# A change to a kernel

A Trainium2 kernel in Tile. Each change is traced through the code before it is run; then its result is given, and at the end why.

## The inputs

From the reference program:

~~~python
D_MODEL = 1024
BATCH = 1
SEQ = 1024
DEPTH = 2
N_HEADS = 16
N_KV_GROUPS = 2
HEADS_PER_GROUP = N_HEADS // N_KV_GROUPS
HEAD_DIM = 64
N_KV_PARTS = 6
N_BRANCH = 3
L_CMP = 32
STRIDE_CMP = 16
L_SLC = 64
N_SEL = 16
WINDOW = 512
Q_CHUNK = 64
CONV_WIDTH = 31
FFN_HIDDEN = -(-(8 * D_MODEL) // (3 * 256)) * 256
EPS = 1e-6
NEG = -1e30
FORCE = 1e9
kernel_name = "yoco_conformer_conv_nsa_hybrid"
_drawn_inputs = setup_inputs
def setup_inputs(seed: int = 0) -> dict:
    key = jax.random.key(seed)
    ks = jax.random.split(key, 32)
    n_a = DEPTH // 2
    n_b = DEPTH - n_a
    D, F = D_MODEL, FFN_HIDDEN
    f32 = jnp.float32
    def w(k, shape, fan_in):
        return jax.random.normal(k, shape, f32) * fan_in ** -0.5
    def gain(k, shape):
        return 1.0 + 0.05 * jax.random.normal(k, shape, f32)
    def bias(k, shape):
        return 0.02 * jax.random.normal(k, shape, f32)
    return {
        "x": jax.random.normal(ks[0], (BATCH, SEQ, D), f32),
        "a_norm": gain(ks[1], (n_a, D)),
        "a_pw1_w": w(ks[2], (n_a, D, 2 * D), D),
        "a_pw1_b": bias(ks[3], (n_a, 2 * D)),
        "a_dw_w": w(ks[4], (n_a, CONV_WIDTH, D), CONV_WIDTH),
        "a_dw_b": bias(ks[5], (n_a, D)),
        "a_ln_g": gain(ks[6], (n_a, D)),
        "a_ln_b": bias(ks[7], (n_a, D)),
        "a_pw2_w": w(ks[8], (n_a, D, D), D),
        "a_pw2_b": bias(ks[9], (n_a, D)),
        "kv_norm": gain(ks[10], (D,)),
        "w_kv": w(ks[11], (D, N_KV_PARTS * N_KV_GROUPS * HEAD_DIM), D),
        "cmp_pos_k": 0.1 * jax.random.normal(ks[12], (L_CMP, HEAD_DIM), f32),
        "cmp_pos_v": 0.1 * jax.random.normal(ks[13], (L_CMP, HEAD_DIM), f32),
        "phi_k_w1": w(ks[14], (L_CMP * HEAD_DIM, HEAD_DIM), L_CMP * HEAD_DIM),
        "phi_k_w2": w(ks[15], (HEAD_DIM, HEAD_DIM), HEAD_DIM),
        "phi_v_w1": w(ks[16], (L_CMP * HEAD_DIM, HEAD_DIM), L_CMP * HEAD_DIM),
        "phi_v_w2": w(ks[17], (HEAD_DIM, HEAD_DIM), HEAD_DIM),
        "b_norm": gain(ks[18], (n_b, D)),
        "b_w_in": w(ks[19], (n_b, D, N_HEADS * HEAD_DIM + N_BRANCH * N_HEADS), D),
        "b_w_out": w(ks[20], (n_b, N_HEADS * HEAD_DIM, D), N_HEADS * HEAD_DIM),
        "ffn_norm": gain(ks[21], (DEPTH, D)),
        "ffn_w_in": w(ks[22], (DEPTH, D, 2 * F), D),
        "ffn_w_out": w(ks[23], (DEPTH, F, D), F),
        "final_norm": gain(ks[24], (D,)),
    }
def setup_inputs(seed=0):
    import zlib
    import numpy as np
    out = dict(_drawn_inputs(seed))
    spreads = {}
    factors = {'a_pw1_b': 3.679,
     'a_ln_b': 4.191,
     'kv_norm': 3.473,
     'cmp_pos_k': 8.0,
     'b_norm': 6.032,
     'cmp_pos_v': 4.911}
    for name, (base, spread) in spreads.items():
        noise = np.random.default_rng([zlib.crc32(name.encode()), seed]).standard_normal(out[name].shape)
        drawn = base * np.exp(spread * noise) if base else spread * noise
        out[name] = __import__('jax').numpy.asarray(drawn.astype(out[name].dtype))
    for name, factor in factors.items():
        out[name] = (out[name] * factor).astype(out[name].dtype)
    return out
~~~

## The kernel

This version passes the check below. Parts that the changes do not touch are left out, as marked.

~~~python
from contextlib import ExitStack
import concourse.bass as bass
import concourse.tile as tile
from concourse import mybir
from concourse.masks import make_identity
import concourse._compat as _compat
def _quiet(msg, *args, **kwargs):
    pass
_compat.warn_once_per_call_stack = _quiet
try:
    bass.log.warn_once_per_call_stack = _quiet
except Exception:
# ... lines 13 to 16 left out
OP = mybir.AluOpType
D = 1024
S = 1024
KT = 8
NC = 2
T = 512
NH = 16
HG = 8
DH = 64
CW = 31
FH = 2816
FT = FH // 128
# ... lines 29 to 34 left out
V_ANORM, V_PW1B, V_DWB, V_LNG, V_LNB, V_PW2B, V_KVN, V_BN, V_FN0, V_FN1, V_FIN = (
    0, 8, 24, 32, 40, 48, 56, 64, 72, 80, 88)
V_DW = 96
V_POSK = V_DW + 8 * CW
V_POSV = V_POSK + LC
NVEC = V_POSV + LC
BT_WIN = S
BT_CMP = S + 640
BT_W = S + 640 + 120
CUTS = {(0, 0): (4, 8, 12, 16, 19), (0, 1): (4, 8, 12, 15, 18),
        (1, 0): (4, 8, 12, 15, 18), (1, 1): (4, 8, 12, 16, 19)}
PARTS = {k: list(zip((0,) + v, v + (FT,))) for k, v in CUTS.items()}
RSTD1 = 5.0
# ... lines 48 to 53 stand in the diff
TAPS = (9, 4), (10, 0)
TAPS_END = (5, 6)
SLOPE = [2.0 ** (-8.0 * (h + 1) / NH) for h in range(NH)]
RAWH = LC - 16
MM = 0.216
HOLD = 4
RATE0 = 1.0
RATE1 = 0.5
LATE = 4.0
ATT0 = 121.0
ATT1 = 262.0
I32 = mybir.dt.int32
RSQRT0 = 1597463007.0
PP = 4
YE = 23
WX = 3
NREG = 3
FIN0 = 60.0
H = T // 2
# ... lines 73 to 77 left out
class Net:
    def __init__(self, tc, x, vec, pw1, pw2, wkv, wq, wg, wo, fin0, fin1, fout0, fout1,
                 phi1, phi2, out):
        self.tc, self.nc = tc, tc.nc
        self.x, self.vec_d, self.pw1, self.pw2 = x, vec, pw1, pw2
        self.wkv, self.wq, self.wg, self.wo = wkv, wq, wg, wo
        self.fin, self.fout = (fin0, fin1), (fout0, fout1)
        self.phi1, self.phi2, self.out = phi1, phi2, out
    def pool(self, name, bufs=1, space=None, side="left"):
        kw = {"name": name, "bufs": bufs}
        if space is not None:
            kw["space"] = space
        else:
            kw["side"] = side
            kw["reuse_waits"] = "tile"
        cm = self.tc.tile_pool(**kw)
        return cm, cm.__enter__()
    def close(self, cm):
        cm.__exit__(None, None, None)
    def mm3(self, ps, w, y, kts):
        nc = self.nc
        wh, wl = w
        n = len(kts)
        for a, k in enumerate(kts):
            yh, yl = y[k]
            for b, (x, y_) in enumerate(((wh, yh), (wh, yl), (wl, yh))):
                nc.tensor.matmul(ps, x[:, a, :], y_, start=a + b == 0,
                                 stop=a == n - 1 and b == 2)
                if self.sides:
                    self.sides.pop(0)()
            if a == 2:
                off, self.off = self.off, []
                for f in off:
                    f()
            yield 3 * MM
    def wload(self, src, kt, cols=128, lo="pool", ring=None):
        nc = self.nc
        if ring is None:
            wr = self.W.tile([128, 8, 128], F32, name="wr", tag="wr", bufs=2)
            wh = self.W.tile([128, 8, 128], F32R, name="wh", tag="wh", bufs=self.wbufs)
            wl = self.W.tile([128, 8, 128], F32R, name="wl", tag="wl", bufs=self.wbufs)
        else:
            wr = self.endp.tile([128, 8, 128], F32, name="wr", tag="wx", bufs=WX)
            wh, wl = [self.endp.tile([128, kt, 128], F32R, name="we", tag="y", bufs=YE)
                      for _ in range(2)]
        nc.sync.dma_start(wr[:, :kt, :cols], src)
        nc.scalar.activation(wh[:, :kt, :cols], wr[:, :kt, :cols], AF.Copy)
        e = nc.gpsimd if lo == "pool" else nc.vector
        e.tensor_tensor(wl[:, :kt, :cols], wr[:, :kt, :cols],
                        wh[:, :kt, :cols].bitcast(F32), OP.subtract)
        return wh[:, :, :cols], wl[:, :, :cols]
    def tmp(self, name, dt=F32):
        return self.tp.tile([128, T], dt, name=name, tag="a", bufs=self.tbufs)
    def mm_ps(self):
        return self.pmm.tile([128, T], F32, name="mm", tag="mm", bufs=self.mbufs)
    def split(self, src, lo="dve"):
        nc = self.nc
        yh = self.yp.tile([128, T], F32R, name="yh", tag="y", bufs=self.ybufs)
        yl = self.yp.tile([128, T], F32R, name="yl", tag="y", bufs=self.ybufs)
        nc.scalar.activation(yh, src, AF.Copy)
        e = nc.gpsimd if lo == "pool" else nc.vector
        self.last = e.tensor_tensor(yl, src, yh.bitcast(F32), OP.subtract)
        return yh, yl
    def sumsq(self, c, k, src, eng, pool=None):
        nc = self.nc
        if k == 0:
            self.acc[c] = self.cp.tile([128, T], F32, name="acc", tag="acc", bufs=2)
            nc.scalar.activation(self.acc[c], src, AF.Square)
        else:
            sq = pool.tile([128, T], F32, name="sq", tag="b") if pool else self.tmp("sq")
            nc.scalar.activation(sq, src, AF.Square)
            eng.tensor_tensor(self.acc[c], self.acc[c], sq, OP.add)
    def rstd_parts(self, tiles):
        nc = self.nc
        ps = self.mm_ps()
        n = 4 * len(tiles)
        def part(i):
# ... lines 155 to 159 left out
        return [lambda i=i: part(i) for i in range(n)]
# ... lines 161 to 168 left out
    def spread(self):
        ps = self.mm_ps()[:, :self.dg.shape[1]]
        self.nc.tensor.matmul(ps, self.ones, self.dg, start=True, stop=True)
        return ps
    def rstd_spread(self, c):
        nc = self.nc
        ps = self.spread()
        r = self.cp.tile([128, T], F32, name="rs", tag="rs", bufs=2)
        nc.scalar.activation(r, ps, AF.Copy)
        self.rs[c] = r
    def rstd(self, c, fill=None, tiles=None, time=RSTD):
        self.sides.extend(self.rstd_parts(tiles or [self.acc[c]]))
        while self.sides and self.go(fill, 0.1):
# ... lines 182 to 184 left out
        self.go(fill, time)
        self.rstd_spread(c)
    def rsqrt(self, total):
# ... lines 188 to 191 left out
        nc.vector.tensor_scalar(v, total, 1.0 / D, EPS, OP.mult, OP.add)
        nc.vector.tensor_scalar(r.bitcast(I32), v.bitcast(I32), -0.5, RSQRT0, OP.mult, OP.add)
        stt = nc.vector.scalar_tensor_tensor
        a = 0.375 ** 0.5
        stt(t, r, a, r, OP.mult, OP.mult)
        nc.vector.tensor_tensor(t, t, v, OP.mult)
        stt(t, t, -1.25 / a, t, OP.add, OP.mult)
        stt(r, t, 1.875, r, OP.add, OP.mult)
        stt(t, r, -0.5, r, OP.mult, OP.mult)
        nc.vector.tensor_tensor(t, t, v, OP.mult)
        stt(r, t, 1.5, r, OP.add, OP.mult)
        return r
    def norm_y(self, c, vcol, split=None):
        nc = self.nc
        y = []
        for k in range(KT):
            t = self.tmp("yt")
            nc.vector.scalar_tensor_tensor(t, self.h[c][k], self.vec[:, vcol + k:vcol + k + 1],
                                           self.rs[c], OP.mult, OP.mult)
            y.append(split(t, k) if split else self.split(t))
        return y
    def blocks7(self, c):
        nc = self.nc
        self.y7 = y = []
        for k in range(KT // 2):
            t = []
            for a in (k, k + KT // 2):
                t.append(self.tmp("yt"))
                yh, yl = self.y[c][a]
                self.later(nc.vector.tensor_tensor(t[-1], yh.bitcast(F32), yl.bitcast(F32),
                                                   OP.add))
            y.append(self.blocks(*t, self.y[c][k], self.y[c][k + KT // 2]))
# ... lines 224 to 231 left out
    def conv_tile(self, c, j):
        nc = self.nc
        u = self.u[c][j]
        dw = lambda w: self.vec[:, V_DW + j * CW + w:V_DW + j * CW + w + 1]
# ... lines 236 to 240 left out
        later(nc.scalar.activation(zb, u[:, 0:T], AF.Identity,
                                   bias=self.vec[:, V_DWB + j:V_DWB + j + 1], scale=dw(0)))
        if n2 > n1:
            ps = self.mm_ps()
            for w in range(n1, n2):
                dg = self.tp.tile([128, 128], F32, name="dgw", tag="dgw", bufs=2)
                nc.scalar.activation(dg, self.ident, AF.Copy, scale=dw(w))
# ... lines 248 to 251 left out
        for a in range(max(n1 - 1, CW - n2)):
            w = 1 + a
            if w < n1:
                t = self.tmp("cv")
                later(nc.scalar.activation(t, u[:, w:w + T], AF.Copy, scale=dw(w)))
                nc.gpsimd.tensor_tensor(zb, zb, t, OP.add)
            w = n2 + a
            if w < CW:
                later(nc.vector.scalar_tensor_tensor(z, u[:, w:w + T], dw(w),
                                                     ps if n2 > n1 + 1 and a == 0 else z,
                                                     OP.mult, OP.add))
            if a % 5 == 4:
                yield 3.3
        later(nc.vector.tensor_tensor(z, z, zb, OP.add))
        if j == 0:
            self.acc[c] = z
        else:
# ... lines 269 to 271 left out
            nc.vector.tensor_tensor(self.acc[c], old, z, OP.add)
        self.z[c][j] = z
        yield 2.0
    def pw1_mm(self, c, j, y, w=None):
        wa, wb = w or (self.wload(self.pw1[j], 8), self.wload(self.pw1[8 + j], 8))
        self.pab[j] = pa, pb = self.mm_ps(), self.mm_ps()
        yield from self.mm3(pa, wa, y, range(KT))
        yield from self.mm3(pb, wb, y, range(KT))
    def pw1_out(self, c, j, r=None):
        nc = self.nc
        pa, pb = self.pab.pop(j)
# ... lines 283 to 289 left out
        nc.scalar.activation(a, pa, AF.Identity, bias=self.vec[:, V_PW1B + j:V_PW1B + j + 1])
# ... lines 291 to 293 left out
        else:
            nc.scalar.activation(u[:, 0:CW - 1], self.u[c - 1][j][:, T:T + CW - 1], AF.Copy)
        nc.vector.scalar_tensor_tensor(u[:, CW - 1:], th, 1.0, a, OP.add, OP.mult)
        self.u[c][j] = u
    def pw1_tile(self, c, j):
        yield from self.pw1_mm(c, j, self.y[c])
        self.pw1_out(c, j)
    def centre(self, c):
        nc = self.nc
        z = self.z[c]
        ps = self.mm_ps()
        nc.tensor.matmul(ps, self.ones, self.acc[c], start=True, stop=True)
        mu = self.tp.tile([128, T], F32, name="mu", tag="mu", bufs=1)
        nc.scalar.activation(mu, ps, AF.Copy, scale=1.0 / D)
        sq = []
        for j in range(KT):
            nc.vector.tensor_tensor(z[j], z[j], mu, OP.subtract)
            if c == 0:
                t = self.Bp.tile([128, T], F32, name="sq", tag="b")
                nc.scalar.activation(t, z[j], AF.Square)
                sq.append(t)
            else:
                self.sumsq(c, j, z[j], nc.vector)
        return sq
    def normal(self, c):
        nc = self.nc
        z = self.z[c]
        y = []
        for j in range(KT):
            self.later(nc.vector.tensor_tensor(z[j], z[j], self.rs[c], OP.mult))
# ... lines 324 to 330 stand in the diff
    def layernorm(self, c):
        yield 4.0
        self.centre(c)
        yield 10.0
        self.sides.extend(self.rstd_parts([self.acc[c]]))
        yield 6.0
# ... lines 337 to 340 left out
    def pw2_tile(self, c, n):
        nc = self.nc
        w = self.wload(self.pw2[n], 8)
        ps = self.mm_ps()
        yield from self.mm3(ps, w, self.yln[c], range(KT))
        h = self.h[c][n]
        nc.vector.scalar_tensor_tensor(h, ps, self.vec[:, V_PW2B + n:V_PW2B + n + 1], h,
                                       OP.add, OP.add)
        self.sumsq(c, n, h, nc.vector if c or n == KT - 1 else nc.gpsimd)
    def blocks(self, t1, t2, y1, y2):
        nc = self.nc
        a1, a2, b1, b2 = t1[:, :H], t1[:, H:], t2[:, :H], t2[:, H:]
        s1, s2 = self.end_tile(), self.end_tile()
        nc.vector.tensor_tensor(s1[:, :H], a2, a1, OP.subtract)
        nc.vector.tensor_tensor(s1[:, H:], b2, s1[:, :H], OP.subtract)
        nc.gpsimd.tensor_tensor(s2[:, :H], b2, a2, OP.subtract)
        nc.gpsimd.tensor_tensor(s2[:, H:], b1, s1[:, H:], OP.subtract)
        left, right = [[x[:, i * H:(i + 1) * H] for x in y2] for i in range(2)]
        out = {1: [x[:, :H] for x in y1], 2: left, 3: right}
        for src, (p, q), e in ((s1, (5, 6), nc.vector), (s2, (7, 4), nc.gpsimd)):
            if self.endp is None:
                hi, lo = [self.yp.tile([128, T], F32R, name="y7", tag="y", bufs=self.ybufs)
                          for _ in range(2)]
            else:
                hi, lo = [self.endp.tile([128, T], F32R, name="y7", tag="y", bufs=YE)
                          for _ in range(2)]
            nc.scalar.activation(hi, src, AF.Copy)
            e.tensor_tensor(lo, src, hi.bitcast(F32), OP.subtract)
            out[p], out[q] = (hi[:, :H], lo[:, :H]), (hi[:, H:], lo[:, H:])
        return out
    def weights7(self, sa, sb, n):
        nc = self.nc
        first = self.endp is None
        raw = []
        for src in (sa, sb):
            self.nraw += 1
            if first and self.nraw % 4 in RAWB:
                t = self.hx.tile([128, 8, 128], F32, name="wr", tag="hx", bufs=2)
            elif first:
                t = self.W.tile([128, 8, 128], F32, name="wr", tag="wr", bufs=2)
            else:
                t = self.endp.tile([128, 8, 128], F32, name="wr", tag="wx", bufs=WX)
            self.wdma = nc.sync.dma_start(t[:, :2 * n], src)
            self.later(self.wdma)
            raw += [t[:, :n], t[:, n:2 * n]]
        a11, a12, a21, a22 = raw
        s = [(self.hx.tile([128, 4, 128], F32, name="ws", tag="hy", bufs=4) if first else
              self.endp.tile([128, 4, 128], F32, name="ws", tag="ws", bufs=4))[:, :n]
             for _ in range(4)]
        tt = nc.vector.tensor_tensor
        tt(s[0], a21, a22, OP.add)
        tt(s[1], s[0], a11, OP.subtract)
        tt(s[2], a11, a21, OP.subtract)
        tt(s[3], a12, s[1], OP.subtract)
        out = {}
        for p, x, e in ((1, a11, 0), (6, s[1], 0), (5, s[0], 1), (2, a12, 0), (7, s[2], 0),
                        (3, s[3], 0), (4, a22, 1)):
            if p in (1, 5, 7, 4):
                w = self.W.tile([128, 8, 128], F32R, name="wh", tag="wh", bufs=self.wbufs)
            else:
                w = self.W.tile([128, 8, 128], F32R, name="wl", tag="wl", bufs=self.wbufs)
            hi, lo = w[:, :n], w[:, n:2 * n]
            nc.scalar.activation(hi, x, AF.Copy)
            (nc.vector if e else nc.gpsimd).tensor_tensor(lo, x, hi.bitcast(F32), OP.subtract)
            out[p] = hi, lo
        return out
    def mm7(self, w, y, n, c11, c22, c12):
        nc = self.nc
        tt = nc.vector.tensor_tensor
        if self.endp is None:
            x1, x2, x3, x4 = [self.mm_ps() for _ in range(4)]
        else:
            x1, x3 = [self.psc.tile([128, T], F32, name="x1", tag="pt", bufs=2)
                      for _ in range(2)]
            x2 = self.psc.tile([128, T], F32, name="x2", tag="sc", bufs=2)
            x4 = self.mm_ps()
        def product(ps, p):
            hi, lo = w[p]
            for a in range(n):
                yh, yl = y[a][p]
                for b, (u, v) in enumerate(((hi, yh), (hi, yl), (lo, yh))):
# ... lines 422 to 426 left out
        def twice(t):
            return t[:, None, :].to_broadcast([128, 2, H])
        pair = lambda t: t.rearrange("p (a n) -> p a n", a=2)
        s, u, v, d = self.end_tile(), self.tmp("u"), self.tmp("v"), self.end_tile()
        yield from product(x1[:, :H], 1)
        nc.scalar.activation(s[:, :H], x1[:, :H], AF.Copy)
        yield from product(x2[:, :H], 2)
        yield from product(x2[:, H:], 6)
        tt(pair(u), pair(x2), twice(s[:, :H]), OP.add)
        c11(u[:, :H])
        yield from product(x3[:, :H], 5)
        yield from product(x3[:, H:], 7)
        tt(pair(v), pair(x3), twice(u[:, H:]), OP.add)
        tt(s[:, H:], x3[:, :H], v[:, H:], OP.add)
        c22(s[:, H:])
        yield from product(x4[:, :H], 3)
        yield from product(x4[:, H:], 4)
        tt(d, x4, v, OP.add)
        c12(d)
    def hx_tiles(self):
        h = []
        for _ in range(2):
            t = self.hx.tile([128, 2, T], F32, name="h1", tag="hx", bufs=2)
            h += [t[:, 0], t[:, 1]]
        return h + [self.hx.tile([128, T], F32, name="h1", tag="hy", bufs=4) for _ in range(4)]
# ... lines 452 to 455 left out
    def ffn_gu7(self, l, j, c):
        nc = self.nc
        w = self.weights7(self.fin[l][j], self.fin[l][FT + j], KT // 2)
# ... lines 459 to 461 left out
        def c11(a):
            nc.scalar.activation(g[:, :H], a, AF.Silu)
        def c22(a):
            up.append(a)
        def c12(a):
            nc.scalar.activation(g[:, H:], a[:, :H], AF.Silu)
            tt(g[:, :H], g[:, :H], a[:, H:], OP.mult)
            tt(g[:, H:], g[:, H:], up[0], OP.mult)
        yield from self.mm7(w, self.y7, KT // 2, c11, c22, c12)
        self.g_split(j, c, g)
    def ffn_gu(self, l, j, c):
        nc = self.nc
        wg = self.wload(self.fin[l][j], 8)
        wu = self.wload(self.fin[l][FT + j], 8)
        pg, pu = self.mm_ps(), self.mm_ps()
        yield from self.mm3(pg, wg, self.y[c], range(KT))
# ... lines 478 to 480 left out
        else:
            th = self.tmp("th")
            nc.scalar.activation(th, pg, AF.Tanh, scale=0.5)
            nc.vector.scalar_tensor_tensor(sg, th, 1.0, pg, OP.add, OP.mult)
        yield from self.mm3(pu, wu, self.y[c], range(KT))
# ... lines 486 to 488 left out
    def g_split(self, j, c, g):
        nc = self.nc
        if self.endp is not None and j >= PARTS[1, 1][-1][0]:
            gh, gl = [self.hp.tile([128, T], F32R, name="ge", tag="h", bufs=8) for _ in range(2)]
        else:
            gh, gl = [self.Gp.tile([128, T], F32R, name="gh", tag=self.gtag) for _ in range(2)]
        nc.scalar.activation(gh, g, AF.Copy)
        e = nc.gpsimd if GPOOL and self.bg is not None and not self.silu else nc.vector
        self.last = e.tensor_tensor(gl, g, gh.bitcast(F32), OP.subtract)
        self.G[c][j] = (gh, gl)
    def ffn_out(self, l, part, n, c):
        nc = self.nc
        a, b = part
        w = self.wload(self.fout[l][n][:, a:b, :], b - a)
        ps = self.mm_ps()
        yield from self.mm3(ps, w, self.G[c], range(a, b))
        h = self.h[c][n]
        nc.vector.tensor_tensor(h, ps, h, OP.add)
        if b == FT:
            self.sumsq(c, n, h, nc.vector)
    def end_outs(self, l, p, c):
        nc = self.nc
        a, b = p
        w = [self.wload(self.fout[l][n][:, a:b, :], b - a, ring="e") for n in range(KT)]
        self.acc[c] = self.cp.tile([128, T], F32, name="acc", tag="acc", bufs=2)
        for t in range(2):
            cols = slice(t * H, (t + 1) * H)
            acc = self.acc[c][:, cols]
            st = self.mm_ps()
            for n in range(KT):
                ps = self.mm_ps()
                y = {k: [x[:, cols] for x in self.G[c][k]] for k in range(a, b)}
                yield from self.mm3(ps[:, :H], w[n], y, range(a, b))
                h = self.h[c][n][:, cols]
                nc.vector.tensor_tensor(h, ps[:, :H], h, OP.add)
                sq = acc if n == 0 else self.endp.tile([128, H], F32, name="se", tag="y",
                                                       bufs=YE)
                nc.scalar.activation(sq, h, AF.Square)
                if 0 < n < KT - 1:
                    nc.vector.tensor_tensor(acc, acc, sq, OP.add)
            if t == 1:
                yield 0.0
            def stats(st=st, acc=acc, sq=sq):
                for i, x in enumerate((acc, sq)):
# ... lines 533 to 536 left out
            def spread(cols=cols, t=t):
                ps = self.spread()
                r = self.cp.tile([128, T], F32, name="rs", tag="rs", bufs=2)
                nc.scalar.activation(r[:, :H], ps, AF.Copy)
                for k in range(0, KT, 2):
                    o = self.endp.tile([128, 2, H], F32, name="oe", tag="y", bufs=YE)
                    for a in range(2):
                        h = self.h[c][k + a][:, cols]
                        g = self.vec[:, V_FIN + k + a:V_FIN + k + a + 1]
                        if t == 1 and a == 1 and k < 6:
                            nc.scalar.activation(h, h, AF.Copy, scale=g)
                            nc.gpsimd.tensor_tensor(o[:, a, :], h, r[:, :H], OP.mult)
                        else:
                            nc.vector.scalar_tensor_tensor(o[:, a, :], h, g, r[:, :H],
                                                           OP.mult, OP.mult)
                    c0 = c * T + t * H
                    nc.sync.dma_start(
                        self.out[k:k + 2, :, c0:c0 + H].rearrange("k p n -> p k n"), o)
            if t == 0:
                self.sides.extend([lambda: None] * 6 + [stats] + [lambda: None] * 30 + [spread])
            else:
                while self.sides:
                    self.sides.pop(0)()
                stats()
                spread()
    def ffn(self, l, c, seven=FT, hold=False):
        late = None
        y7 = self.blocks7(c)
        for p in PARTS[l, c]:
            end = p[1] - 1 if self.endp is not None and p[1] == FT else p[0]
            for j in range(*p):
                yield from (self.ffn_gu7 if j >= seven else self.ffn_gu)(l, j, c)
                if seven < FT and seven - 3 <= j < seven:
                    self.mark(self.last)
                    next(y7, None)
                    next(y7, None)
                if j == end and late is not None:
                    yield from late
            late = self.ffn_outs(l, p, c)
        if not hold:
            yield from late
        self.late = late
    def ffn_outs(self, l, p, c):
        for n in range(KT):
            yield from self.ffn_out(l, p, n, c)
    def kv_tile(self, i, c):
        nc = self.nc
        w = self.wload(self.wkv[i], 8)
        ps = self.mm_ps()
        yield from self.mm3(ps, w, self.y[c], range(KT))
        if i in (0, 1):
            raw = self.Pp.tile([128, RAWH + T], F32, name=f"raw{i}", tag="PW", bufs=6)
            if c:
                nc.scalar.activation(raw[:, :RAWH], self.rawt[i], AF.Copy)
            nc.scalar.activation(raw[:, RAWH:], ps, AF.Copy)
            if not c:
                nc.scalar.activation(self.rawt[i], raw[:, T:], AF.Copy)
            self.raw[i] = raw
        elif i in (2, 4):
            kh = self.tmp("kh", F32R)
            nc.scalar.activation(kh, ps, AF.Copy)
            c0 = (SLC0 if i == 2 else WIN0) + c * T
            nc.vector.tensor_tensor(self.K2[:, c0:c0 + T], ps, kh.bitcast(F32), OP.subtract)
            kd = self.dram.tile([128, T], F32, name=f"kd{i}_{c}")
            nc.sync.dma_start(kd, kh.bitcast(F32))
            self.kd[i, c] = kd
        else:
            v = self.tmp("v")
            nc.scalar.activation(v, ps, AF.Copy)
            self.off.append(lambda: self.v_rows(v, i, c))
    def v_rows(self, v, i, c):
        nc = self.nc
        pt = self.mm_ps()
# ... lines 610 to 613 left out
        for g in range(2):
            vt = self.tmp("vt", F32R)
            v4 = vt.rearrange("p (t d) -> p t d", t=4)
            nc.scalar.activation(v4[:, :, 0:DH], src[:, :, g, :], AF.Copy)
            nc.vector.tensor_tensor(v4[:, :, DH:], src[:, :, g, :],
                                    v4[:, :, 0:DH].bitcast(F32), OP.subtract)
            vd = self.dram.tile([128, T], F32, name=f"vd{g}_{i}_{c}")
# ... lines 621 to 628 left out
    def block_rows(self, i, c):
# ... lines 630 to 633 left out
        for h in range(2):
            blk = self.Pp.tile([128, T], F32, name="blk", tag="pp", bufs=PP)
            bv = blk[:, :16 * n].rearrange("p (l g n) -> p l g n", l=8, g=2)
            for g in range(2):
                rows = slice(g * DH, (g + 1) * DH)
                raw = self.raw[i][rows, :]
                pos = self.pos[i][rows, :].rearrange("p (l e) -> p l e", e=2)
                for e in range(2):
                    src = bass.AP(tensor=raw.tensor, offset=raw.offset + o0 + h * 16 + e,
                                  ap=[raw.ap[0], [2, 8], [16, n]])
                    add = pos[:, h * 8:(h + 1) * 8, e:e + 1].to_broadcast([DH, 8, n])
                    nc.vector.tensor_tensor(bv[e * DH:(e + 1) * DH, :, g, :], src, add, OP.add)
            out.append(bv)
        return out
    def compress(self, i, c, blk):
        nc = self.nc
        n0, n = (0, NCMP // 2) if c == 0 else (NCMP // 2, NCMP - NCMP // 2)
        def first():
# ... lines 652 to 658 left out
            nc.vector.scalar_tensor_tensor(hid, hid, 1.0, ps, OP.add, OP.mult)
            nc.vector.tensor_scalar(hid, hid, 0.5, None, OP.mult)
            self.off.append(lambda: second(hid.rearrange("p (g n) -> p g n", g=2)))
        def second(hid):
            ps = self.psc.tile([128, T], F32, name="cps", tag="sc", bufs=2)
            if i == 0:
# ... lines 665 to 668 left out
                nc.scalar.activation(kh[:, :n], ps[:, :n], AF.Copy)
                nc.vector.tensor_tensor(self.K2[:, n0:n0 + n], ps[:, :n],
                                        kh[:, :n].bitcast(F32), OP.subtract)
# ... lines 672 to 674 left out
            else:
# ... lines 676 to 681 left out
                nc.scalar.activation(v[:, :, 0:DH], src, AF.Copy)
                nc.vector.tensor_tensor(v[:, :, DH:], src, v[:, :, 0:DH].bitcast(F32),
                                        OP.subtract)
                nc.sync.dma_start(self.Vc[n0:n0 + n].bitcast(F32), v.bitcast(F32))
        self.off.append(first)
    def q_tile(self, j, c):
        nc = self.nc
        w = self.wload(self.wq[j], 8)
        ps = self.mm_ps()
        yield from self.mm3(ps, w, self.y[c], range(KT))
        for g in range(2):
# ... lines 693 to 696 left out
            nc.scalar.activation(q[a], ps[a], AF.Copy, scale=f)
            nc.vector.scalar_tensor_tensor(q[b], ps[a], f, q[a].bitcast(F32),
                                           OP.mult, OP.subtract)
            qd = self.dram.tile([128, T], F32, name=f"qd{g}_{j}_{c}")
            nc.sync.dma_start(qd, q.bitcast(F32))
            self.qd[g, j, c] = qd
    def gate_tile(self, c):
        nc = self.nc
        w = self.wload(self.wg, 8, cols=48)
        ps = self.mm_ps()
        yield from self.mm3(ps[:48], w, self.y[c], range(KT))
        g = self.tmp("gt")
        nc.scalar.activation(g[:48], ps[:48], AF.Tanh, scale=0.5)
        def rows():
            pt = self.mm_ps()
# ... lines 712 to 714 left out
            nc.vector.tensor_scalar(self.gates[:, c * 4:(c + 1) * 4, :],
                                    pt[:, :192].rearrange("p (q n) -> p q n", q=4),
                                    0.5, 0.5, OP.mult, OP.add)
# ... lines 718 to 736 left out
    def split_att(self, src, k):
        nc = self.nc
        if k < 5:
            t = self.Pp.tile([128, 2 * T], F32R, name="yP", tag="PS", bufs=5)
            yh, yl = t[:, :T], t[:, T:]
        else:
            yh, yl = [self.Gp.tile([128, T], F32R, name="yP", tag="g") for _ in range(2)]
# ... lines 744 to 788 left out
    def scores(self, out, K1, q, g, head, i, win):
        nc = self.nc
        ql = (i % 4) * 128
        hi = slice(g * DH, (g + 1) * DH)
# ... lines 793 to 806 left out
        key1 = key0 - WIN0 if win else 0
# ... lines 808 to 810 left out
        for a in range(m):
            k0, k1 = a * w, min((a + 1) * w, n)
            ps = self.psc.tile([128, T], F32, name="sc", tag="sc", bufs=2)
            nc.tensor.matmul(ps[:, :k1 - k0], q[:, ql:ql + 128],
                             K1[win][:, key1 + k0:key1 + k1],
                             start=True, stop=False)
            nc.tensor.matmul(ps[:, :k1 - k0], q[hi, ql:ql + 128],
                             self.K2[hi, key0 + k0:key0 + k1], start=False, stop=True)
            for e, (br, p0, pn, b0) in enumerate(segs):
# ... lines 820 to 828 left out
                nc.vector.tensor_tensor_reduce(
                    P[:, s0:s1], ps[:, s0 - k0:s1 - k0], self.base[:, b0 + s0 - p0:b0 + s1 - p0],
                    SLOPE[head], init, OP.add, OP.max, mx[:, col:col + 1])
# ... lines 832 to 835 left out
        for e, (br, p0, pn, b0) in enumerate(segs):
# ... lines 837 to 839 left out
        for e, (br, p0, pn, b0) in enumerate(segs):
# ... lines 841 to 844 left out
    def packs(self, c, win):
        q0 = 4 * c
        if win:
# ... lines 848 to 851 left out
        by = {n: [e for e in ent if len(e[1]) == n] for n in (1, 2, 3, 4)}
        full = [[e] for e in by[4]]
        part = []
        while by[3]:
            part.append([by[3].pop(0)] + ([by[1].pop(0)] if by[1] else []))
        while by[2]:
            part.append([by[2].pop(0)] + ([by[2].pop(0)] if by[2] else []))
        return full + part if win else part + full
    def moved(self, P, rows, width, pieces):
# ... lines 861 to 866 left out
        nc.scalar.activation(ph[:rows, :width], pt[:rows, :width], AF.Copy)
        nc.vector.tensor_tensor(pl[:rows, :width], pt[:rows, :width],
                                ph[:rows, :width].bitcast(F32), OP.subtract)
        return ph, pl
    def values(self, V, P, c, g, j, win, po):
        nc = self.nc
        fresh = [win]
        def pack_step(pieces, rows, width, prods, last):
# ... lines 875 to 878 left out
            def mult():
                cost = 0.0
                for e, (v, w0, o0, n) in enumerate(prods):
                    for h in range(2):
                        nc.tensor.matmul(po[:, o0:o0 + n], v, got[h][:rows, w0:w0 + n],
# ... lines 884 to 887 left out
                if last:
                    t, o = self.tmp("ot"), self.tmp("o")
                    nc.scalar.activation(t[0:DH], po[DH:128], AF.Copy)
                    nc.vector.tensor_tensor(o[0:DH], po[0:DH], t[0:DH], OP.add)
# ... lines 892 to 894 left out
        steps = []
        if not win:
            nv = NCMP if c else NCMP // 2
            pieces = [(i, 0, nv, (i % 4) * 128) for i in range(4 * c, 4 * c + 4)]
            steps.append(pack_step(pieces, nv, T, [(self.Vc[:nv, g, :], 0, 0, T)], False))
        packs = self.packs(c, win)
        for a, pack in enumerate(packs):
            pieces, prods, oc = [], [], 0
            for kk, qs in pack:
                prods.append((V[:, 1 if win else 0, kk, :], oc, (qs[0] % 4) * 128,
                              128 * len(qs)))
                for i in qs:
                    pc = (kk - max(i - 4, 0)) * 128 if win else 64 + kk * 128
                    pieces.append((i, pc, 128, oc))
                    oc += 128
            steps.append(pack_step(pieces, 128, oc, prods, not win and a == len(packs) - 1))
        return steps
    def attention(self, c):
        nc = self.nc
        for j in range(HG):
            self.od[c, j] = self.dram.tile([128, T], F32, name=f"od{c}_{j}")
        tiles = range(4 * c, 4 * c + 4)
        heads = [(g, j) for g in range(2) for j in range(HG)]
        KV, Q = {}, {}
        def sc(a, win, out):
# ... lines 920 to 923 left out
            if win:
                Q[a] = self.Qp.tile([128, T], F32R, name="qt", tag="qt", bufs=2)
                nc.sync.dma_start(Q[a].bitcast(F32), self.qd[g, j, c])
            for i in tiles:
                yield from self.scores(out, KV[g][0], Q[a], g, g * HG + j, i, win)
# ... lines 929 to 932 left out
        for a, (g, j) in enumerate(heads):
            V = KV[g][1]
            po = self.psc.tile([128, T], F32, name="po", tag="po", bufs=1)
            for win in (True, False):
                nxt = (a, False) if win else (a + 1, True)
                P[nxt] = {}
# ... lines 939 to 945 stand in the diff
                    while k < nch and k * lead < (n + 1) * nch:
                        k += 1
                        x = next(s, None)
                        if x is not None:
                            yield x
# ... lines 951 to 956 left out
    def o_split(self, c, split):
        nc = self.nc
        y = []
        for j in range(HG):
            o = self.tmp("o")
            self.mark(nc.sync.dma_start(o, self.od[c, j]))
            y.append(split(o, j))
        return y
    def split_o(self, src, k):
        nc = self.nc
        if k < 5:
            t = self.Pp.tile([128, 2 * T], F32R, name="yP", tag="PS", bufs=5)
            yh, yl = t[:, :T], t[:, T:]
        else:
            yh, yl = [self.Pp.tile([128, T], F32R, name="yP", tag="PW", bufs=6)
                      for _ in range(2)]
        nc.scalar.activation(yh, src, AF.Copy)
        nc.vector.tensor_tensor(yl, src, yh.bitcast(F32), OP.subtract)
        return yh, yl
    def wo_tile(self, c, n, pool=None):
        nc = self.nc
        w = self.wload(self.wo[n], 8)
        ps = self.mm_ps()
# ... lines 980 to 984 left out
        yield from self.mm3(ps, w, self.yo[c], range(KT))
        nc.vector.tensor_tensor(t, ps, t, OP.add)
        if pool is None:
            self.hd2[c, n] = self.dram.tile([128, T], F32, name=f"hw{c}_{n}")
# ... lines 989 to 991 left out
        self.sumsq(c, n, t, nc.vector)
    def final(self, c, fill=None):
        nc = self.nc
        self.rstd(c, fill)
        for k in range(KT):
            t = self.tmp("o")
            nc.vector.scalar_tensor_tensor(t, self.h[c][k], self.vec[:, V_FIN + k:V_FIN + k + 1],
                                           self.rs[c], OP.mult, OP.mult)
            nc.sync.dma_start(self.out[k, :, c * T:(c + 1) * T], t)
    def h_store(self, c, hd):
        for k in range(KT):
            hd[c, k] = self.dram.tile([128, T], F32, name=f"hd{c}_{k}")
            self.nc.sync.dma_start(hd[c, k], self.h[c][k])
    def h_load(self, c, hd, pool=None):
        self.h[c] = []
        for k in range(KT):
            t = (pool or self.hp).tile([128, T], F32, name=f"h{c}", tag="h", bufs=8)
            self.nc.sync.dma_start(t, hd[c, k])
            self.h[c].append(t)
    def behind(self, bg, rate):
        self.bg, self.rate, self.owed = bg, rate, 0.0
    def go(self, main, time=1e9):
        if main is None:
            return False
        while time > 0:
            x = next(main, None)
            if x is None:
                return False
            time -= x
            if self.bg is not None:
                self.owed += x * self.rate
                while self.owed > 0:
                    y = next(self.bg, None)
                    if y is None:
                        self.bg = None
                        break
                    self.owed -= y
        return True
# ... lines 1030 to 1037 left out
    def run(self):
# ... lines 1039 to 1044 left out
        w_cm, self.W = self.pool("w")
# ... lines 1046 to 1051 left out
        self.wbufs, self.tbufs, self.ybufs, self.mbufs = WB, 5, 32, 8
# ... lines 1053 to 1057 left out
        self.vec = cp.tile([128, V_POSK], F32, name="vec")
# ... lines 1059 to 1062 left out
        self.u, self.z, self.G = {0: {}, 1: {}}, {0: {}, 1: {}}, {0: {}, 1: {}}
        self.pab, self.endp, self.y7 = {}, None, None
        self.phi, self.qd, self.kd, self.vd, self.od, self.raw = {}, {}, {}, {}, {}, {}
        self.hd, self.hd2 = {}, {}
        self.nraw = 0
        self.off, self.bg, self.marks, self.sides = [], None, {}, []
        self.h = [[self.hp.tile([128, T], F32, name="h0", tag="h", bufs=8) for k in range(KT)],
                  self.hx_tiles()]
        nc.scalar.activation(self.halfb, self.ones[:, :KT], AF.Silu)
# ... lines 1072 to 1086 stand in the diff
        nc.vector.tensor_scalar(taps, taps, 0.5, None, OP.mult)
        def ffn_y(l, c):
            self.y[c] = self.norm_y(c, V_FN0 if l == 0 else V_FN1)
        def conv(c):
            for j in range(KT):
                while (j + 1 not in self.u[c] if j + 1 < KT else
                       c == 0 and 0 not in self.u[1]):
                    yield 0.5
                yield from self.conv_tile(c, j)
        def background():
            yield from conv(1)
            yield from self.layernorm(1)
        def every(f, r, c, *a):
            for n in r:
                yield from f(c, n, *a)
        go = self.go
        TILE = 24 * MM
# ... lines 1104 to 1117 stand in the diff
        self.y[0] = self.norm_y(0, V_ANORM)
        for k in range(KT):
            self.sumsq(1, k, self.h[1][k], nc.gpsimd, self.Bp)
        self.behind(conv(0), RATE0)
        go(g)
        self.pw1_out(0, 1, self.rs[0])
        g = every(self.pw1_tile, range(2, KT), 0)
        go(g, C1 * TILE)
        self.rstd(1, g)
        go(g, 2 * TILE)
        self.y[1] = self.norm_y(1, V_ANORM)
        go(g)
        fill = every(self.pw1_tile, range(KT), 1)
        go(fill, HOLD * 2 * TILE)
        self.rest()
        go(fill, 2.0)
        sq = self.centre(0)
        go(fill, 6.0)
# ... lines 1136 to 1142 stand in the diff
        ffn_y(0, 0)
        self.mark(self.last)
        go(fill)
        go(self.ffn(0, 0, N7, True))
        self.rest()
        self.mark(self.wdma)
        self.mark(self.last)
        self.normal(1)
        self.h[1] = self.hx_tiles()
        for k in range(KT):
            self.later(nc.sync.dma_start(self.h[1][k], self.x[k, :, T:]))
        go(self.late)
# ... lines 1155 to 1159 left out
        go(g, 4.0)
# ... lines 1161 to 1163 left out
        self.y[0] = self.norm_y(0, V_KVN)
        self.yp, self.tp, self.ybufs, self.tbufs = old
        go(g)
# ... lines 1167 to 1183 left out
        for i in range(2):
            p0 = V_POSK if i == 0 else V_POSV
            nc.sync.dma_start(self.pos[i], self.vec_d[:, p0:p0 + LC])
# ... lines 1187 to 1190 left out
        go(self.keys_values(0))
        g = self.queries(0)
        go(g, 2.5 * TILE)
# ... lines 1194 to 1196 left out
        go(g)
        self.behind(self.attention(0), ATT0 / (FFN - 3 * TILE))
        go(self.ffn(0, 1, hold=True))
        self.rest()
        self.yo[0] = self.o_split(0, self.split_o)
        go(self.late)
# ... lines 1203 to 1205 left out
        go(g, 4.0)
        self.rstd(1, g)
        self.y[1] = self.norm_y(1, V_KVN)
        go(g)
        go(self.keys_values(1))
        g = self.queries(1)
        go(g, 2.5 * TILE)
# ... lines 1213 to 1215 left out
        go(g)
        self.behind(self.attention(1), ATT1 / (FFN - 3 * TILE))
        go(self.ffn(1, 0, hold=True))
# ... lines 1219 to 1222 left out
        def split_end(src, k):
            yh, yl = [ap.tile([128, T], F32R, name="yo", tag="y", bufs=YE) for _ in range(2)]
            nc.scalar.activation(yh, src, AF.Copy)
            nc.vector.tensor_tensor(yl, src, yh.bitcast(F32), OP.subtract)
            return yh, yl
        self.yo[1] = self.o_split(1, split_end)
        self.h[1] = {}
        go(late, LATE)
        go(every(self.wo_tile, range(KT), 1, ap))
        go(late, LATE1)
        self.endp = ap
        self.rstd(1, late, time=RSTD1)
        ffn_y(1, 1)
        go(late)
        self.silu = True
        g = self.ffn(1, 1, NREG, True)
        go(g, FIN0)
        self.final(0, g)
        go(g)
        go(self.end_outs(1, PARTS[1, 1][-1], 1))
# ... lines 1243 to 1245 left out
def _layout(inp):
# ... lines 1247 to 1256 left out
    vec = np.concatenate(
# ... lines 1258 to 1268 left out
    for i, s in enumerate("kv"):
        for g in range(2):
            phi2[i][:, g, g * DH:(g + 1) * DH] = a[f"phi_{s}_w2"]
    r = dict(
        x=a["x"][0].T.reshape(KT, 128, S), vec=vec, pw1=tiles(a["a_pw1_w"][0]),
# ... lines 1274 to 1293 left out
~~~

## The check

Each version is built for the chip and then run in the instruction-level simulator with its race detector on. The run must end, and the outputs must be finite and agree with the reference within bounds. A version can fail by a data race, a semaphore race, a deadlock, NaN or inf, wrong values, a read of memory that it has not written, or a refusal by the build. The simulator fills memory that was never written with NaN and refuses most reads of bytes that still belong to an earlier tile. Tile gives a tile its slot at its first write; tiles of one tag take their slots in the order in which the code first writes them, while other ready work may be reordered; a deadlock over slots is found when the kernel is built.

## Change 1, to the kernel above

~~~diff
--- before.py
+++ after.py
@@ -48,6 +48,10 @@
 N7 = 14
 PRE = 1
 RAWB = (1, 2)
+LNP = ()
+LNF = 8.0
+LEAD = (.5, .5), (.6, .6)
+W0P = ()
 ATTL = 2.0
 GPOOL = 0
 LATE1 = 3.0
@@ -324,7 +328,7 @@
             s = self.tmp("si")
             nc.scalar.activation(s, z[j], AF.Silu, bias=self.vec[:, V_LNB + j:V_LNB + j + 1],
                                  scale=self.vec[:, V_LNG + j:V_LNG + j + 1])
-            y.append(self.split(s))
+            y.append(self.split(s, "pool" if c == 0 and j in LNP else "dve"))
         if c == 0:
             self.mark(self.last)
         self.yln[c] = y
@@ -939,7 +943,7 @@
                 s = sc(*nxt, P[nxt]) if nxt[0] < NH else iter(())
                 nch = 4 * (2 if c else 1) + (1 if win else 0)
                 steps = self.values(V, P.pop((a, win)), c, g, j, win, po)
-                lead = -(-3 * len(steps) // 5) if c else len(steps) // 2
+                lead = max(1, round(LEAD[c][win] * len(steps)))
                 k = 0
                 for n, (move, mult) in enumerate(steps):
                     yield move()
@@ -1072,15 +1076,21 @@
         self.silu = True
         order = tc.manual_schedule(engines={mybir.EngineType.PE})
         order.__enter__()
+        raw = [self.W.tile([128, 8, 128], F32, name="wr", tag="wr", bufs=2) for _ in range(2)]
+        w0 = [[self.W.tile([128, 8, 128], F32R, name=n, tag=n, bufs=self.wbufs)
+               for n in ("wh", "wl")] for _ in range(2)]
         with tc.manual_schedule(engines={mybir.EngineType.SP}):
-            nc.sync.dma_start(self.vec, self.vec_d[:, :V_POSK])
-            wa = self.wload(self.pw1[0], 8, lo="dve")
-            for c in range(NC):
-                for k in range(KT):
-                    nc.sync.dma_start(self.h[c][k], self.x[k, :, c * T:(c + 1) * T])
-                if c == 0:
-                    w00 = wa, self.wload(self.pw1[8], 8)
-                    w01 = self.wload(self.pw1[1], 8)
+            nc.sync.dma_start(self.vec[:, :KT], self.vec_d[:, :KT])
+            for k in range(KT):
+                if k % 2 == 0:
+                    nc.sync.dma_start(raw[0][:, k:k + 2], self.pw1[0][:, k:k + 2])
+                nc.sync.dma_start(self.h[0][k], self.x[k, :, :T])
+                if k % 2 == 0:
+                    nc.sync.dma_start(raw[1][:, k:k + 2], self.pw1[8][:, k:k + 2])
+            nc.sync.dma_start(self.vec[:, KT:], self.vec_d[:, KT:V_POSK])
+            w01 = self.wload(self.pw1[1], 8)
+            for k in range(KT):
+                nc.sync.dma_start(self.h[1][k], self.x[k, :, T:])
         nc.vector.tensor_scalar(self.halfb, self.vec[:, V_PW1B + KT:V_PW1B + 2 * KT], 0.5, None,
                                 OP.mult)
         taps = self.vec[:, V_DW:V_POSK]
@@ -1104,14 +1114,26 @@
         FFN = (FT * 48 + KT * FT * 3) * MM
         yr = []
         for k in range(KT):
-            h, gk = self.h[0][k], self.vec[:, V_ANORM + k:V_ANORM + k + 1]
+            if k % 2 == 0:
+                for i in range(2):
+                    hi, lo = [w[:, k:k + 2] for w in w0[i]]
+                    nc.scalar.activation(hi, raw[i][:, k:k + 2], AF.Copy)
+                    (nc.gpsimd if i in W0P else nc.vector).tensor_tensor(
+                        lo, raw[i][:, k:k + 2], hi.bitcast(F32), OP.subtract)
+            h, gk = self.h[0][k], self.vec[:, k:k + 1]
             yh = self.yp.tile([128, T], F32R, name="yh", tag="y", bufs=self.ybufs)
             yl = self.yp.tile([128, T], F32R, name="yl", tag="y", bufs=self.ybufs)
             nc.scalar.activation(yh, h, AF.Copy, scale=gk)
             nc.vector.scalar_tensor_tensor(yl, h, gk, yh.bitcast(F32), OP.mult, OP.subtract)
             yr.append((yh, yl))
             self.sumsq(0, k, h, nc.gpsimd)
-        go(self.pw1_mm(0, 0, yr, w00))
+        self.pab[0] = [self.mm_ps(), self.mm_ps()]
+        for k in range(KT):
+            yh, yl = yr[k]
+            for ps, (wh, wl) in zip(self.pab[0], w0):
+                for b, (x, y) in enumerate(((wh, yh), (wh, yl), (wl, yh))):
+                    nc.tensor.matmul(ps, x[:, k, :], y, start=k + b == 0,
+                                     stop=k == KT - 1 and b == 2)
         g = self.pw1_mm(0, 1, yr, (w01, self.wload(self.pw1[9], 8)))
         self.rstd(0, g)
         self.pw1_out(0, 0, self.rs[0])
@@ -1136,7 +1158,7 @@
         self.rstd(0, fill, sq)
         self.normal(0)
         self.behind(background(), RATE1)
-        go(fill, 4.0)
+        go(fill, LNF)
         go(every(self.pw2_tile, range(KT), 0))
         go(fill, 2.5)
         self.rstd(0, fill)
~~~

### Trace

1. The diff, hunk by hunk.
- Hunk 1: new constants `LNP = ()`, `LNF = 8.0`, `LEAD`, `W0P = ()`.
- Hunk 2: `normal` passes an explicit `lo` argument to `split`.
- Hunk 3: `lead` in `attention` comes from `LEAD`, which paces score emission against value steps (tags `sc`, `pt`, `po`, the P tiles).
- Hunk 4: the prologue creates two `wr` tiles (`raw`, bufs=2) and two `wh`/`wl` pairs (`w0`). The `vec` load is split in two, `raw` loads in pieces, and `wload(pw1[1])` moves before the `h[1]` loads. SP order is manual.
- Hunk 5: `w0` is split per k pair, `gk` is reindexed, and an interleaved matmul loop into two `mm` PSUM tiles replaces `pw1_mm(0, 0, ...)`.
- Hunk 6: `go(fill, 4.0)` becomes `go(fill, 8.0)`.

2. Hunk 2. `j in ()` is false, so `lo` is "dve", the default of `split`. The instructions are identical.

3. Hunk 4, `vec` coverage. The loads write columns `[0,8)` and `[8,V_POSK)`, with V_POSK = 96 + 248 = 344, the width of the tile. No gap remains. `V_ANORM` is 0, so `self.vec[:, k:k + 1]` names the same columns as before, all inside the first load. `halfb` reads columns 16 to 24 and `taps` reads 96 to 344, both in the second load and both traced after it.

4. Hunk 4, `raw` coverage. k = 0, 2, 4, 6 write `[0:2]`, `[2:4]`, `[4:6]`, `[6:8]` of each `raw[i]`, all 128 columns. `raw[0]` holds `pw1[0]` and `raw[1]` holds `pw1[8]`, matching `wa`, `wb` of `pw1_mm` for j = 0. Each piece is 2 × 128 × 4 = 1024 B per partition, F32 to F32 with no cast, legal on the SP queue.

5. Do the `wr` slots form a cycle? `raw[0]` and `raw[1]` take both slots at k = 0. The third tile, in `w01 = self.wload(self.pw1[1], 8)`, needs a release of `raw[0]` or `raw[1]`. The readers of `raw[0]` are the ACT copies and DVE subtracts of hunk 5, the last at k = 6. These depend on `raw` DMAs that precede the `w01` DMA in the manual SP order. The `h[1]` loads queue behind the blocked DMA, and none of the `raw[0]` readers needs `h[1]`. The SP side holds no cycle.

6. Do the `wh`/`wl` tags form one? Tiles of one tag are first written in the order in which the code writes them. In code order the writes of tag `wh` are:
- first, `nc.scalar.activation(wh[:, :kt, :cols], wr[:, :kt, :cols], AF.Copy)` inside the `wload` for `w01`, in hunk 4;
- second, `nc.scalar.activation(hi, raw[i][:, k:k + 2], AF.Copy)` at k = 0, i = 0, which first writes `w0[0]`'s `wh` in hunk 5;
- third, the same line at i = 1.

The `tile()` calls for `w0` come earlier, but a slot is given at first write, so creation order does not count. `w01`'s `wh` is therefore first written before `w0[0]`'s `wh`.

7. Following that chain with the slots:
- The first write of `w0[0].wh` (k = 0) comes after the first write of `w01.wh`.
- `w01.wh` is written by a copy that reads `w01.wr`, so it needs that DMA.
- The DMA into `w01.wr` needs a `wr` slot, and both of the two are held by `raw[0]` and `raw[1]`.
- `raw[0]` is released only after all its readers, among them the k = 0 copy into `w0[0].wh`.
- `raw[1]` likewise needs the copy into `w0[1].wh`, which is also behind `w01.wh`.

The chain returns to its start. Neither slot can be freed. Tag `wl` gives the same cycle: `w01.wl` is written by the gpsimd subtract in `wload`, which reads `w01.wr`, before the DVE subtract into `w0[i].wl`, which is a reader of `raw[i]`.

8. Does any line break the cycle? `wbufs` = WB is not printed, but its size does not matter, because the cycle runs through write order and the `wr` count, which is printed as `bufs=2` in both places. The `hx` route of `RAWB` belongs to `weights7`, not `wload`. With `ring=None`, `wload` uses tag `wr`. In the old code each `wload` wrote `wr`, `wh`, `wl` in one sequence, so the readers of a `wr` tile came in the code before the next-but-one `wr` was written. Here the third `wr` write and its `wh` write stand in the code before any reader of the first two. The ACT queue is outside the manual schedule, so other work may be reordered, yet these first writes share one tag and keep their order. No printed line opens the cycle, and it holds on every schedule.

9. Hunk 5, matmuls. The two `mm_ps()` tiles are [128, 512] fp32, 2 KiB each, one bank each. k = 0, b = 0 carries `start` for each tile; k = 7, b = 2 carries `stop`. The Trainium skill, page "PSUM — Partial Sum Buffer", states that a first matmul clears written-bits only in the bank holding its output, so the two interleaved groups in separate banks do not disturb each other. The operand pairs (wh,yh), (wh,yl), (wl,yh) match `mm3`. `x[:, k, :]` for k = 1 is covered by the k = 0 split of `[0:2]`, and k = 7 by `[6:8]`. `pw1_out` unpacks `self.pab.pop(0)` into `pa` from `pw1[0]` and `pb` from `pw1[8]`, in the right order.

10. What went with the removed `go(pw1_mm(0, 0, ...))`: the `sides` and `off` hooks of `mm3`, both lists empty at that point, and background stepping, with `bg` still None. Nothing is lost.

11. Hunk 3. For c = 0 `lead` is round(n/2) against n // 2; Python rounds 2.5 to 2 and 3.5 to 4. For c = 1 it is round(0.6n) against ceil(0.6n): n = 4 gives 2 against 3, n = 5 gives 3 against 3. With `lead` ≤ n, the last trip has `k * lead < n * nch` true for every k < nch, so all `nch` chunks are still drawn. The P tile allocation in `scores` is left out, so its slot pressure cannot be traced.

12. Hunk 6. More of `pw1_tile(1, ·)` is emitted before `pw2_tile(0, ·)`. `background` waits through `conv`'s check on `self.u[c]`, so no read moves ahead of its write. `go(fill)` later drains the remainder.

13. Weighing. The values, coverage and PSUM flags of the new prologue check out. The cycle of steps 6 to 8, between the two `wr` slots and the first-write order of tags `wh` and `wl`, lies at the very start of the kernel and does not depend on timing. It ranks above any possible slot pressure from hunks 3 and 6. The forecast is a deadlock over slots, found when the kernel is built.

Verdict before the run: it deadlocks (chance of passing: 17 in 100).

### Result

The version deadlocked.

~~~text
DeadlockException: Deadlock detected!
Tile wr_136 (needed by I-139, InstDMACopy from kernel.py::127) is waiting for a slot of tag 'wr' (without tag= or offset=, a tile's tag is its name) of pool 'w' (bufs=2); all of that tag's slots are held by wr_110, wr_111.
Tile dgw_467 (needed by I-468, InstActivation from kernel.py::251) is waiting for a slot of tag 'dgw' (without tag= or offset=, a tile's tag is its name) of pool 'tmp' (bufs=2); all of that tag's slots are held by dgw_461, dgw_464.
If the tiles on a line above must be live at the same time, raise bufs= for their tag or give some of them another tag.
  line 1311, in kernel: with tile.TileContext(nc, schedule_with_timeline_sim=True) as tc:
~~~

## Trying a fix

Steps 6 and 7 found this fault. `wr_136` is the tile of `w01`, and `wr_110` and `wr_111` are the two `raw` tiles. The `dgw_467` line likely only follows, its matmuls queued behind those on `w0`. A repair can trace the splits of `raw` before `w01`.

~~~diff
--- before.py
+++ after.py
@@ -1089,7 +1089,4 @@
                     nc.sync.dma_start(raw[1][:, k:k + 2], self.pw1[8][:, k:k + 2])
             nc.sync.dma_start(self.vec[:, KT:], self.vec_d[:, KT:V_POSK])
-            w01 = self.wload(self.pw1[1], 8)
-            for k in range(KT):
-                nc.sync.dma_start(self.h[1][k], self.x[k, :, T:])
         nc.vector.tensor_scalar(self.halfb, self.vec[:, V_PW1B + KT:V_PW1B + 2 * KT], 0.5, None,
                                 OP.mult)
@@ -1128,4 +1125,8 @@
             yr.append((yh, yl))
             self.sumsq(0, k, h, nc.gpsimd)
+        with tc.manual_schedule(engines={mybir.EngineType.SP}):
+            w01 = self.wload(self.pw1[1], 8)
+            for k in range(KT):
+                nc.sync.dma_start(self.h[1][k], self.x[k, :, T:])
         self.pab[0] = [self.mm_ps(), self.mm_ps()]
         for k in range(KT):
~~~

After the move, tags `wr`, `wh` and `wl` are first written for `raw` and `w0`, then for `w01`, so every reader of `raw` can run before the third `wr` is needed. No tile is added. `h[1]` is first read by `sumsq(1, ...)`, which stays later. The new risks are a second manual SP block and a slot fault in `attention` that the prologue hid; both look smaller than the cure. Chance of passing: 80 in 100.

The patched version passed the check.

The run confirms that the build orders the patched prologue and that the check passes with hunks 3 and 6 unchanged; it tested neither hunk alone, and the patched version was not run on a chip. The patch cures the fault for the check. It gives up placing the `w01` and `h[1]` loads in the first SP block. Moving only the copies of `w01` behind the split loop would be another place to mend, untested. That the `dgw` wait only followed rests partly on left-out lines and stays likely.

## Why change 1 failed

The deciding rule is the check's own: tiles of one tag are first written in the order in which the code writes them, whatever the order of the `tile()` calls. In the original kernel each `wload` wrote its `wh` and `wl` straight after its own DMA, so no reader of its `wr` stood in the code behind a later `wr` that had to wait for that slot.

On a chip. The build stops while the instructions are being ordered, so no program exists and nothing reaches a chip.

The trace in hindsight. Steps 6 and 7 decided it. The message shows the wait for a `wr` slot and its two holders; it does not name the order of the `wh` and `wl` writes, which follows from the check's rule and fits the passing run. Step 1 is wrong on one point that decides nothing: `wload(pw1[1])` did not move before the `h[1]` loads, since the old loop already issued it at `c == 0`, ahead of them. Step 8 holds too: the message names no wait for a `wh` or `wl` slot, and the size of WB did not matter. Step 11 left the slot pressure in `scores` open. The patched version keeps `LEAD` and `LNF` as the change set them and passes, so hunks 3 and 6 brought no fault that the check finds. The trace did not foresee the `dgw` wait, which is likely a consequence of the same stall.

To carry over. When a change splits a load from the copies that consume it, list in code order the first writes of every tag involved. Where a later load must wait for a slot, check that no operation depending on that load first-writes a tile of some tag in the code before the readers that must free the slot first-write their own tiles of that tag.
